# A change to a kernel

A Trainium2 kernel in raw Bass. Each change is traced through the code before it is run; then its result is given, and at the end why.

## The inputs

From the reference program:

~~~python
D_MODEL = 1024
BATCH = 1
SEQ = 256
DEPTH = 2
MLA_HEADS = 8
MLA_NOPE = 64
MLA_ROPE = 32
MLA_V = 64
MLA_Q_RANK = 768
MLA_KV_RANK = 256
DSA_HEADS = 4
DSA_DIM = 64
IDX_HEADS = 8
IDX_DIM = 32
DSA_TOPK_MAX = 256
RET_HEADS = 4
RET_DK = 64
RET_DV = 64
RET_CHUNK = 128
D_FF = 4 * D_MODEL
ROPE_THETA = 10000.0
EPS = 1e-6
Q_BLOCK = 128
MIX_WIDTH = MLA_HEADS * MLA_V + DSA_HEADS * DSA_DIM + RET_HEADS * RET_DV
MLA_COLS = (MLA_Q_RANK, MLA_KV_RANK, MLA_ROPE)
DSA_COLS = (DSA_HEADS * DSA_DIM, DSA_DIM, DSA_DIM, IDX_HEADS * IDX_DIM, IDX_DIM, IDX_HEADS)
RET_COLS = (RET_HEADS * RET_DK, RET_HEADS * RET_DK, RET_HEADS * RET_DV, RET_HEADS * RET_DV)
SPLITS = MLA_COLS + DSA_COLS + RET_COLS
IN_WIDTH = sum(SPLITS)
DEPTH_2 = 1
ATT_PATTERNS = ((128, 1), (512, 4), (2048, 16))
N_ATT_GROUPS = 3
HEADS_PER_GROUP = 4
ATT_HEADS = N_ATT_GROUPS * HEADS_PER_GROUP
HEAD_DIM = 64
ATT_WIDTH = ATT_HEADS * HEAD_DIM
ATT_OUT_WIDTH = HEADS_PER_GROUP * HEAD_DIM
RWKV_HEADS = 8
def setup_inputs(seed=0):
    out = dict(first_inputs(seed))
    for name, value in second_inputs(seed + 1).items():
        if name != "x":
            out[name + "_2"] = value
    return out
def setup_inputs(seed=0):
    import zlib
    import numpy as np
    out = dict(_drawn_inputs(seed))
    spreads = {}
    factors = {'q_norm_gain_2': 3.31,
     'k_norm_gain_2': 5.541,
     'rwkv_ln_b_2': 4.073,
     'b_group_router_2': 56.13,
     'b_expert_router_2': 3.072}
    for name, (base, spread) in spreads.items():
        noise = np.random.default_rng([zlib.crc32(name.encode()), seed]).standard_normal(out[name].shape)
        drawn = base * np.exp(spread * noise) if base else spread * noise
        out[name] = jnp.asarray(drawn.astype(out[name].dtype))
    for name, factor in factors.items():
        out[name] = (out[name] * factor).astype(out[name].dtype)
    return out
~~~

## The kernel

This version passes the check below. Parts that the changes do not touch are left out, as marked.

~~~python
from contextlib import ExitStack
import numpy as np
import concourse.bass as bass
import concourse.mybir as mybir
from concourse.alu_op_type import AluOpType as ALU
F32 = mybir.dt.float32
F32R = mybir.dt.float32r
ACT = mybir.ActivationFunctionType
AX = mybir.AxisListType
def col_blocks(width):
    return [(c, min(512, width - c)) for c in range(0, width, 512)]
P = 128
SEQ, D = 256, 1024
T = SEQ // P
KD = D // P
# ... lines 16 to 18 left out
MLA_H, NOPE, ROPE, MLA_V = 8, 64, 32, 64
QK = NOPE + ROPE
Q_RANK, KV_RANK = 768, 256
DSA_H, DSA_E = 4, 64
IDX_H, IDX_E = 8, 32
TOPK = min(256, SEQ // 4)
RET_H, RET_E = 4, 64
D_FF = 4 * D
IN_COLUMNS = (("cq", Q_RANK), ("ckv", KV_RANK), ("kr", ROPE), ("aq", DSA_H * DSA_E), ("ak", DSA_E), ("av", DSA_E), ("qi", IDX_H * IDX_E),
# ... lines 28 to 39 left out
RW_H, RW_E = 8, 64
# ... lines 41 to 45 left out
EG, EPG, D_EXP = 4, 8, 512
NE = EG * EPG
# ... lines 48 to 50 left out
LEVELS = [2 ** i for i in range(1, 7)]
G_MIX, G_QKV, G_MLP, G_RET, N_GAIN = 0, 8, 16, 24, 26
SLOT = 4096
# ... lines 54 to 63 left out
        self.full, self.read = full, {"A": read_act, "V": read_dve}
        self.u, last, cnt = {}, {}, {"A": 0, "V": 0}
        for stage, i, bank, eng in plan:
# ... lines 67 to 71 left out
        self.n, self.cnt = len(self.u), cnt
class UnitView:
    def __init__(self, units, eng, psum, turn=None):
        self.U, self.e, self.ps, self.turn = units, eng, psum, turn
# ... lines 76 to 81 left out
    def bank(self, key):
        banks = self.U.u[key][1]
        return self.ps[:, banks[0]:banks[-1] + 1, :].rearrange("p b w -> p (b w)")
    def begin(self, key):
        prev = self.U.u[key][4]
        for eng in "AV":
            self._wait_count(eng, max((c for e, c in prev if e == eng), default=0))
        return self.bank(key)
# ... lines 90 to 93 left out
    def finish(self, key, ins):
        self.issued += 1
        assert self.U.u[key][0] == self.issued, (key, self.issued)
        ins.then_inc(self.U.full, 1)
    def wait_full(self, key):
        if self.U.u[key][0] > self.seen["full"]:
            self.seen["full"] = self.U.u[key][0]
            self.e.wait_ge(self.U.full, self.full_count(key))
        return self.bank(key)
    def emptied_by(self, key, ins, eng):
        n, bank, want, idx, _ = self.U.u[key]
# ... lines 105 to 112 left out
class RoundUnits:
    def __init__(self, full, read_act, read_dve, plan):
        self.full, self.read = full, {"A": read_act, "V": read_dve}
        self.u, cnt, last = {}, {"A": 0, "V": 0}, {}
        for key, bank, eng in plan:
            cnt[eng] += 1
            last[bank] = (eng, cnt[eng])
        self.cnt, self.n = dict(cnt), len(plan)
        seen, cnt = {}, {"A": 0, "V": 0}
        for key, bank, eng in plan:
            cnt[eng] += 1
            before = (*seen[bank], 0) if bank in seen else (*last[bank], 1)
            self.u[key] = (len(self.u) + 1, bank, eng, cnt[eng], before)
            seen[bank] = (eng, cnt[eng])
class RoundView:
    def __init__(self, units, eng, psum, body):
        self.U, self.e, self.ps, self.body = units, eng, psum, body
    def bank(self, key):
        return self.ps[:, self.U.u[key][1], :]
    def full_at(self, key, ago=0):
        return (self.body + (1 - ago)) * self.U.n + self.U.u[key][0]
    def begin(self, key):
        eng, idx, ago = self.U.u[key][4]
        self.e.wait_ge(self.U.read[eng], (self.body + (1 - ago)) * self.U.cnt[eng] + idx)
        return self.bank(key)
    def finish(self, key, ins):
        ins.then_inc(self.U.full, 1)
    def wait_full(self, key, ago=0):
        self.e.wait_ge(self.U.full, self.full_at(key, ago))
        return self.bank(key)
    def emptied_by(self, key, ins):
        ins.then_inc(self.U.read[self.U.u[key][2]], 1)
    def wait_emptied(self, key, ago=0):
        _, _, eng, idx, _ = self.U.u[key]
        self.e.wait_ge(self.U.read[eng], (self.body + (1 - ago)) * self.U.cnt[eng] + idx)
class Signal:
    def __init__(self, sem, per_turn):
        self.sem, self.per_turn = sem, per_turn
    def wait(self, eng, k, turn=None):
# ... lines 152 to 164 left out
        self.per, self.last = per, held
class SplitWeights:
# ... lines 167 to 182 left out
    def wait_loaded(self, eng, j, turn):
        mine = [i for i in range(self.n) if i % self.raws == j % self.raws]
        eng.wait_ge(self.loaded[j % self.raws], turn * (16 * len(mine)) + 16 * (mine.index(j) + 1))
    def wait_hi(self, eng, j, turn):
        eng.wait_ge(self.hi, turn * self.n + j + 1)
    def wait_lo(self, eng, j, turn, ago=0):
        order = self.lo_order[self.pieces[j][1]]
        eng.wait_ge(self.lo[self.pieces[j][1]], (turn + (self.looped - ago)) * len(order) + order.index(j) + 1)
    def wait_raw_free(self, eng, j, turn):
        ago, i = self.held_before(j, self.raws)
        if self.looped or not ago:
            self.wait_lo(eng, i, turn, ago)
    def wait_split_free(self, view, j, turn):
# ... lines 196 to 199 left out
        if unit is None:
            view.e.wait_ge(self.used, (turn + (self.looped - ago)) * len(self.used_order) + self.used_order.index(i) + 1)
        elif ago:
            view.e.wait_ge(self.U.full, turn * self.U.n + self.U.u[unit][0])
# ... lines 204 to 207 left out
GROUPS = [(True, t, (h, h + 2)) for t in range(T) for h in range(2)] + \
# ... lines 209 to 211 left out
IDX_UNITS = [(t, (h, h + 4)) for t in range(T) for h in range(IDX_H // 2)]
RET_UNITS = [(t, s, h) for t, s in ((0, 0), (1, 0), (1, 1)) for h in range(2)]
# ... lines 214 to 319 left out
def in_columns(w):
    ends = np.cumsum([0] + [n for _, n in IN_COLUMNS])
    at = {name: slice(ends[i], ends[i + 1]) for i, (name, _) in enumerate(IN_COLUMNS)}
# ... lines 323 to 338 left out
def piece_offsets(pieces, shape):
    at, out = 0, {}
    for name, _, _ in pieces:
        out[name] = at
        at += shape(name)[0] * shape(name)[1]
    return out, at
# ... lines 345 to 350 left out
EPT = 2
MOE_SLOTS = 3 * EPT
SLOTS_E = 64
PASSES = SEQ // SLOTS_E
# ... lines 355 to 360 stand in the diff
    for h in range(2):
        plan += [(("gate", h), 4, "A"), (("up", h), 5, "V"), (("hT", h), 4, "A"), (("gt", h), 6, "A"),
                 (("y", h, 0), 5, "V"), (("y", h, 1), 7, "V")]
    return plan + [(("gx", i), bank, "V") for i, bank in enumerate(GATHER_BANKS)]
def shape_tables():
# ... lines 366 to 370 left out
    for dim in (ROPE, DSA_E):
# ... lines 372 to 379 left out
    before, mid = (i[:, None] <= i[None, :]), (i < P // 2)[:, None]
# ... lines 381 to 403 left out
    c["places"] = np.tile(np.arange(SLOTS_E), (P, 1))
# ... lines 405 to 417 left out
def offsets(tables, names):
    at, out = 0, {}
# ... lines 420 to 423 left out
def program(nc, io, out):
    tables = shape_tables()
    with ExitStack() as ctx:
        def sb(name, words, rows=P):
            return ctx.enter_context(nc.sbuf_tensor(name, [rows, words], F32))
        def sem(name):
            return ctx.enter_context(nc.semaphore(name))
# ... lines 431 to 442 left out
        gains2 = sb("gains2", 3 * KD)
        stat = sb("stat", 96)
        stat2 = sb("stat2", 224)
        turns_i = ctx.enter_context(nc.sbuf_tensor("turns_i", [P, 2], mybir.dt.int32))
        rows_low = ctx.enter_context(nc.sbuf_tensor("rows_low", [P, T, D], F32R))
        with ExitStack() as first_block:
            def first_sb(name, shape, dtype=F32R):
                return first_block.enter_context(nc.sbuf_tensor(name, [P] + shape, dtype))
            arena1 = first_sb("arena1", [20368], F32)
            dsa_mask = first_sb("dsa_mask", [T, SEQ])
            eye_r = first_sb("eye_rounded", [P])
# ... lines 454 to 459 left out
        with ExitStack() as moe_rounded:
            moe_rounded.enter_context(nc.sbuf_tensor("under_y", [P, 29572], F32))
            y_parts = moe_rounded.enter_context(nc.sbuf_tensor("y_parts", [P, 2, D], F32R))
        with ExitStack() as moe_rounded:
            moe_rounded.enter_context(nc.sbuf_tensor("under_take", [P, 20784], F32))
            takeT = moe_rounded.enter_context(nc.sbuf_tensor("takeT", [P, SEQ], F32R))
        with ExitStack() as moe_rounded:
            moe_rounded.enter_context(nc.sbuf_tensor("under_rows", [P, 15936], F32))
            rows_high = moe_rounded.enter_context(nc.sbuf_tensor("rows_high", [P, T, D], F32R))
            moe_rounded.enter_context(nc.sbuf_tensor("under_pair", [P, 320], F32))
            take_pair = moe_rounded.enter_context(nc.sbuf_tensor("take_pair", [P, T, 2 * EPT, SLOTS_E], F32R))
        arena2 = sb("arena2", 29572)
        with ExitStack() as projections:
            def second_sb(name, shape, dtype=F32R):
                return projections.enter_context(nc.sbuf_tensor(name, [P] + shape, dtype))
# ... lines 475 to 481 left out
        psum = ctx.enter_context(nc.psum_tensor("psum", [P, 8, 512], F32))
# ... lines 483 to 485 left out
        def first(name):
# ... lines 487 to 502 left out
        qTm = area(12176, MLA_H * SEQ).rearrange("p (h s) -> p h s", h=MLA_H)
        kTm = area(14224, MLA_H * SEQ).rearrange("p (h s) -> p h s", h=MLA_H)
        dsaT = area(16272, 3 * SEQ).rearrange("p (c s) -> p c s", c=3)
        retT = area(17040, 4 * SEQ).rearrange("p (c s) -> p c s", c=4)
# ... lines 507 to 575 left out
        xe_pair = area(12352, 2 * KD * P).rearrange("p (j k n) -> p k j n", j=2, k=KD)
# ... lines 577 to 580 left out
        give = [area(18816 + 256 * j, T * P).rearrange("p (t j n) -> p t j n", t=T, j=EPT) for j in range(2)]
        gate_rows = area(19328, SEQ)
        place, gate_tab = (area(19584 + 272 * j, PASSES * NE * T + EPT * T).rearrange("p (e t) -> p e t", t=T) for j in range(2))
# ... lines 584 to 586 left out
        fullest = stat2[:, 192:196]
        turns_f = stat2[:, 196:197]
# ... lines 589 to 604 left out
        LW = SplitWeights(layer_pieces(), LU, raw_loaded, sem("weights_hi"), {"P": sem("weights_lo_pool"), "V": sem("weights_lo_dve")},
# ... lines 606 to 628 left out
        PW = SplitWeights(second_pieces(), SU, raw2_loaded, sem("weights2_hi"), {"P": sem("weights2_lo"), "V": sem("weights2_lo_dve")},
# ... lines 630 to 666 left out
        gate_ready = sem("gate_ready")
        EU = RoundUnits(sem("moe_unit_full"), sem("moe_emptied_act"), sem("moe_emptied_dve"), moe_plan())
        moe_loaded = [sem(f"moe_loaded{s}") for s in range(MOE_SLOTS)]
# ... lines 670 to 676 stand in the diff
        y_zero = sem("y_zero")
        FU = Units(sem("final_unit_full"), sem("final_emptied_act"), sem("final_emptied_dve"), [("acc", 2 * t + c, 2 * t + c, "VA"[t]) for c in range(2) for t in range(T)])
        def second_weight(name):
# ... lines 680 to 684 left out
            return io["w_out_2"][0, :, b * 512:b * 512 + 512].rearrange("(k p) n -> p k n", p=P), KD, 512
# ... lines 686 to 688 left out
        def second_slot(name):
            _, k, w = second_weight(name)
# ... lines 691 to 697 left out
        def piece_words(W, j):
            _, k, w = layer_weight(W.pieces[j][0], 0) if W is LW else second_piece(W.pieces[j][0])
            return k * w
        def split_low(W, eng, j, turn):
            n = piece_words(W, j)
            W.wait_hi(eng, j, turn)
# ... lines 704 to 716 left out
        def _(sp):
            sp.dma_start(shared_c[:], io["shared_c"]).then_inc(shared_loaded, 16)
            for l in range(DEPTH):
                for j, (name, _, _) in enumerate(LW.pieces):
                    LW.wait_raw_free(sp, j, l)
                    src, k, w = layer_weight(name, l)
                    sp.dma_start(LW.raw(j, k * w), src).then_inc(raw_loaded[j % RAWS], 16)
# ... lines 724 to 728 left out
            for j, (name, _, _) in enumerate(PW.pieces):
# ... lines 730 to 732 left out
                src, k, w = second_piece(name)
                sp.dma_start(PW.raw(j, k * w), src).then_inc(raw2_loaded[j % RAWS2], 16)
# ... lines 735 to 761 left out
            for name, _ in SW.blocks:
                s = SW.where[name][0]
                src, k, w = second_weight(name)
                sp.dma_start(slot(s, k * w).rearrange("p (k n) -> p k n", k=k), src).then_inc(slot_loaded[s], 16)
            def matrices(first_expert):
                for i, w in enumerate(("w_expert_gate_2", "w_expert_up_2", "w_expert_down_2")):
                    for j in range(EPT):
                        yield moe_slot[EPT * i + j], io[w][first_expert + j], EPT * i + j
# ... lines 770 to 774 left out
            for load in loads:
                units.wait_full(load[-1])
                if load is loads[0]:
# ... lines 778 to 782 left out
                    sp.wait_ge(xn2_low, 2)
                if load[0] == "R":
                    sp.dma_start(resident[load[1]], kept[load[1]]).then_inc(resident_loaded[load[1]], 16)
# ... lines 786 to 812 stand in the diff
                cols = slice(c * 512, (c + 1) * 512)
                sp.dma_start(out[0].rearrange("(t p) d -> p t d", p=P)[:, :, cols], y_out[:, :, cols]).then_inc(out_stored, 16)
            sp.wait_ge(out_stored, 32)
        def bridge(pe, units, key, n):
            bank = units.begin(key)
            for _ in range(n):
                pe.matmul(bank[:, 0:SEQ], ident, shared("causal")[:, 0:SEQ], start=True, stop=True)
        def transposes(pe, units, stage, src, js=range(4)):
# ... lines 821 to 833 left out
        def token_major(pe, units, key, lhs, w, ks=None):
            n, k = w.shape[2], w.shape[1]
            ks = ks or range(k)
# ... lines 837 to 842 left out
        def _(pe):
            def split_products(W, units, h, weight, turn):
# ... lines 845 to 848 left out
                def arrived(name):
                    j = W.index[name]
                    _, k, w = weight(name)
                    W.wait_lo(pe, j, turn)
                    return [W.part(j, which, k * w).rearrange("p (k n) -> p k n", k=k) for which in range(2)]
                def read(name, ins):
                    if W.pieces[W.index[name]][2] is None:
                        ins.then_inc(W.used, 1)
                def part(stage, name, cols, first_k, first, last, h=h, last_read=True):
                    w = arrived(name)
                    nk = w[0].shape[1]
# ... lines 860 to 870 left out
            pe.sem_inc(LU.full, LU.n)
            pe.sem_inc(LW.used, len(LW.used_order))
# ... lines 873 to 875 left out
            with pe.Fori(0, DEPTH) as l:
                units = UnitView(LU, pe, psum, l)
                product, arrived, read, part = split_products(LW, units, hTp, lambda name: layer_weight(name, l), l)
# ... lines 879 to 887 left out
                def retention_out(t):
                    bank = units.begin(("retO", t))
                    for h in range(RET_H):
                        mine = [i for i, u in enumerate(RET_UNITS) if (u[0], u[2]) == (t, h % 2)]
                        for i in mine:
                            s = RET_UNITS[i][1]
                            ins = pe.matmul(bank[:, h * RET_E:(h + 1) * RET_E], ret_s[i][:, h // 2 * P:(h // 2 + 1) * P],
                                            proj[:, s, C_RV + h * RET_E:C_RV + (h + 1) * RET_E],
                                            start=(i == mine[0]), stop=(i == mine[-1]))
                    units.finish(("retO", t), ins)
                def index_scores(units_of):
                    for i in units_of:
                        t, heads = IDX_UNITS[i]
                        bank, nk = units.begin(("idxS", i)), (t + 1) * P
                        for j, h in enumerate(heads):
                            r = slice(IDX_E * (h % 4), IDX_E * (h % 4 + 1))
# ... lines 904 to 922 stand in the diff
                    for c in range(len(GROUPS[g][2]) * (GROUPS[g][1] + 1)):
                        ins = pe.transpose(bank[:, c * P:(c + 1) * P], scores[g % 2][:, c * P:(c + 1) * P], ident)
                    units.finish(("PT", g), ins)
                def attend_values(g):
                    dsa, t, heads = GROUPS[g]
                    units.wait_emptied(("PT", g))
                    bank = units.begin(("O", g))
                    for j, h in enumerate(heads):
                        for s in range(t + 1):
                            c = j * (t + 1) + s
                            v = proj[:, s, C_AV:C_AV + DSA_E] if dsa else kv[:, s, h, NOPE:NOPE + MLA_V]
# ... lines 934 to 936 left out
                def turn_mix(j):
                    bank = units.begin(("mixT", j))
                    src = (mix_mla, mix_rest)[j // 2]
# ... lines 940 to 996 left out
                for t in range(T):
                    bank = units.begin(("retT", t))
                    for c in range(4):
                        ins = pe.transpose(bank[:, c * P:(c + 1) * P], proj[:, t, C_RQ + c * P:C_RQ + (c + 1) * P], ident)
# ... lines 1001 to 1018 stand in the diff
                retention_out(0)
                project_q(2, 0)
                turn_probs(0)
                turn_probs(1)
# ... lines 1023 to 1030 stand in the diff
                project_kv(1)
                turn_probs(2)
                turn_probs(3)
# ... lines 1034 to 1132 left out
            _, _, _, part2 = split_products(PW, units, hTp2, second_piece, 0)
# ... lines 1134 to 1190 left out
            for i in range(NA + 2):
                if i < NA:
                    t, hg = ATT_UNITS[i]
                    bank, nk = units.begin(("S", i)), (t + 1) * P
# ... lines 1195 to 1225 left out
            def turn_rw(js):
                for j in js:
                    t, src = j // 4, (bufA, bufB, bufK, bufR)[j % 4]
# ... lines 1229 to 1253 left out
            for t in range(T):
# ... lines 1255 to 1263 left out
                last = len(LEVELS) - 1
                for i in range(len(LEVELS)):
# ... lines 1266 to 1279 left out
                    for par in range(2):
                        n, m = 2 * t + par, core[par]
                        units.wait_emptied(("X", 8 * n + i), *([("TT", 8 * n + i)] if i else []))
# ... lines 1283 to 1346 left out
            def project_out2(t, c, ks):
                if ks[0] % 4 == 0:
                    units.wait_emptied(("mixT", 2 * t + ks[0] // 4))
# ... lines 1350 to 1410 left out
            def give_back(halves_, last=False):
                for c in halves_:
                    for t in range(T):
                        for part in range(2):
                            ins = pe.matmul(final.bank(("acc", 2 * t + c)), takeT[:, t * P:(t + 1) * P], y_parts[:, part, c * 512:(c + 1) * 512],
                                            start=False, stop=(last and part == 1))
                        if last:
# ... lines 1418 to 1420 left out
            pe.wait_ge(take_ready, 1)
            for i, bank in enumerate(GATHER_BANKS):
# ... lines 1423 to 1429 stand in the diff
                    if (at, s) in RESIDENT:
                        j = RESIDENT[at, s]
# ... lines 1432 to 1439 stand in the diff
                    give_back(range(2))
                for i, stage in enumerate(("gate", "up")):
                    if last and stage == "up":
                        give_rows_before()
                    w = [arrived(EPT * i + j, KD) for j in range(EPT)]
                    bank = units.begin((stage, h))
# ... lines 1446 to 1453 stand in the diff
                units.wait_emptied(("up", h))
                bank = units.begin(("hT", h))
                for f in range(D_EXP // P):
# ... lines 1457 to 1475 stand in the diff
                        bank = units.begin(("gx", i))
                        units.finish(("gx", i), gather(i, bank))
            first_body = written_out(pe)
            with pe.Fori(0, first_body) as body:
                for h in range(2):
                    turn(body, h)
            for at in WRITTEN_OUT:
                turn(first_body + (at - WRITTEN_OUT[0]) // 2, at % 2, at)
            units = RoundView(EU, pe, psum, first_body + (len(WRITTEN_OUT) // 2 - 1))
# ... lines 1485 to 1509 left out
        def high_transposed(act, units, stage, gain, h, ready, js=range(4)):
            for j in js:
                bank = units.wait_full((stage, j))
                for kk in range(2):
                    k, g = 2 * j + kk, gain(2 * j + kk)
                    src = bank[:, kk * SEQ:(kk + 1) * SEQ]
                    ins = act.activation(h[:, 0, k, :], src, ACT.Copy, **({} if g is None else {"scale": g}))
                ins.then_inc(ready.sem, 1)
        def low_transposed(dve, units, stage, nth, gain, h, ready, turn, js=range(4), before=0):
            for i, j in enumerate(js):
                bank = units.wait_full((stage, j))
                ready.wait(dve, 4 * nth + before + i + 1, turn)
                for kk in range(2):
                    k, g = 2 * j + kk, gain(2 * j + kk)
                    src, hi, lo = bank[:, kk * SEQ:(kk + 1) * SEQ], h[:, 0, k, :].bitcast(F32), h[:, 1, k, :]
# ... lines 1525 to 1529 left out
        def high_parts(act, W, units, turn):
            done = [0]
            def split_high(n):
                for j in range(done[0], min(n + 1, W.n)):
                    w = piece_words(W, j)
                    W.wait_loaded(act, j, turn)
                    W.wait_split_free(units, j, turn)
# ... lines 1537 to 1540 left out
        def _(act):
            act.dma_start(gains[:], io["gains"][0]).then_inc(gains_loaded, 16)
            act.dma_start(gains2[:, 0:3 * KD], io["gains2"]).then_inc(gains2_loaded, 16)
            act.wait_ge(consts_set, 1)
            with act.Fori(0, DEPTH) as l:
# ... lines 1546 to 1565 left out
                def rectify(units_of):
                    for i in units_of:
                        t, heads = IDX_UNITS[i]
                        bank, n = units.wait_full(("idxS", i)), len(heads) * (t + 1) * P
# ... lines 1570 to 1572 left out
                def exponentials(g):
                    nk = (GROUPS[g][1] + 1) * P
                    bank = units.wait_full(("S", g))
# ... lines 1576 to 1581 left out
                    act.sem_inc(probs_ready.sem, 1)
# ... lines 1583 to 1594 left out
                for t in range(T):
                    bank = units.wait_full(("dsaT", t))
# ... lines 1597 to 1623 left out
                for t in range(T):
                    bank = units.wait_full(("retT", t))
# ... lines 1626 to 1643 left out
                act.activation(ret_rstd, ret_var, ACT.Sqrt, bias=eps_c, scale=1.0 / RET_E).then_inc(ret_std_ready.sem, 1)
# ... lines 1645 to 1652 left out
                for j in range(4):
                    bank = units.wait_full(("mlaT", 4 + j))
                    dst = kTm[0:NOPE, 4 * (j % 2):4 * (j % 2) + 4, j // 2 * P:(j // 2 + 1) * P]
# ... lines 1656 to 1740 left out
            for j in range(6):
                dst = (qT, kT)[j // 3][:, 2 * (j % 3):2 * (j % 3) + 2, :].rearrange("p c s -> p (c s)")
                empty(("qkT", j), dst, 512)
            act.wait_ge(preproc_done, 1)
            for i in range(NA + 1):
# ... lines 1746 to 1754 left out
                if i < NA:
                    n = GRP * (ATT_UNITS[i][0] + 1) * P
                    act.wait_ge(att_max, i + 1)
                    act.activation(att_s[i % 2][:, 0:n], units.wait_full(("S", i))[:, 0:n], ACT.Exp,
# ... lines 1759 to 1761 left out
                    act.sem_inc(att_exp, 1)
# ... lines 1763 to 1811 left out
            units.wait_full(("rank", T))
            act.wait_ge(fills_ready, 1)
# ... lines 1814 to 1820 stand in the diff
                    bank = units.wait_full(("y", h, c), ago)
                    act.activation(y_parts[:, 0, c * 512:(c + 1) * 512], bank, ACT.Copy, scale=gate_slot).then_inc(y_high, 1)
            bodies = act.value_load(turns_i[0:1, 0:1], min_val=TURNS // 2, max_val=TURNS // 2 * PASSES)
            with act.Fori(0, bodies) as body:
                units = RoundView(EU, act, psum, body)
# ... lines 1826 to 1859 left out
        def _(pool):
            pool.sem_inc(LW.lo["P"], len(LW.lo_order["P"]))
            pool.sem_inc(pool_started, 1)
            pool.wait_ge(x_loaded, 16)
            pool.sem_inc(x_done.sem, 2 * T)
            for l in range(DEPTH):
# ... lines 1866 to 1886 left out
                rotate(pool, *halves(heads_of(C_RQ, C_RV, RET_E)), *angles(RET_E), pool_tmp).then_inc(ret_roped.sem, 1)
# ... lines 1888 to 1904 left out
            for n, (t, par) in enumerate(CORE):
# ... lines 1906 to 1910 left out
                pool.tensor_tensor(m["TT"], m["TT"], eye, ALU.add).then_inc(core_start, 1)
        @block.vector
        def _(dve):
# ... lines 1914 to 1916 left out
            dve.sem_inc(LW.lo["V"], len(LW.lo_order["V"]))
# ... lines 1918 to 1921 left out
            dve.tensor_tensor(gains2[:, 2 * KD:3 * KD], gains2[:, 2 * KD:3 * KD], gains2[:, 0:KD], ALU.mult).then_inc(gain_product, 1)
            for l in range(DEPTH):
# ... lines 1924 to 1936 left out
                def index_scores(t):
                    nk = (t + 1) * P
# ... lines 1939 to 1957 left out
                def select_keys(t, rounds):
                    nk = (t + 1) * P
# ... lines 1960 to 1969 left out
                def negative_max(g):
                    dsa, t, heads = GROUPS[g]
                    nk, nh = (t + 1) * P, len(heads)
                    bank = units.wait_full(("S", g))[:, 0:nh * nk].rearrange("p (h k) -> p h k", h=nh)
# ... lines 1974 to 1982 left out
                def attend_out(g):
                    dsa, t, heads = GROUPS[g]
                    bank, nh = units.wait_full(("O", g)), len(heads)
                    step = heads[1] - heads[0]
                    dst = (mix_rest if dsa else mix_mla)[:, t, 0:512].rearrange("p (h e) -> p h e", e=MLA_V)
# ... lines 1988 to 2020 left out
                dve.tensor_scalar(rstd[:, 0:T], rstd[:, 0:T], QK ** -0.5, None, ALU.mult).then_inc(rstd_q_ready.sem, 1)
# ... lines 2022 to 2026 left out
                    units.emptied_by(("retS", i), dve.tensor_tensor(
                        ret_s[i].rearrange("p (h s) -> p h s", h=2), bank[:, 0:2 * P].rearrange("p (h s) -> p h s", h=2),
                        decay[:, t - s, h0:RET_H:2, :], ALU.mult), "V")
# ... lines 2030 to 2254 left out
            for i in range(NA + 2):
                if i < NA:
                    t, hg = ATT_UNITS[i]
                    nk = (t + 1) * P
                    m = rowmax[:, i % 2:i % 2 + 1]
                    dve.tensor_reduce(m, units.wait_full(("S", i))[:, 0:GRP * nk], AX.X, ALU.max)
# ... lines 2261 to 2281 left out
            def head_norm(t, step):
# ... lines 2283 to 2294 left out
                elif step == 2:
                    dve.tensor_reduce(var, sq, AX.X, add).then_inc(gn_ss, 1)
# ... lines 2297 to 2311 left out
            def gate_rw(u):
# ... lines 2313 to 2317 left out
                dve.tensor_tensor(a, a, g, add).then_inc(mixed, 1)
            every = lambda name: second(name).unsqueeze(1).to_broadcast([P, PAIRS, P])
            for t in range(T):
                for par in range(2):
# ... lines 2322 to 2325 left out
                    for name, dst, mask in (("NT", "NT", "minus_strict"), ("N", "T", "minus_level1"), ("Mak", "Mak", "minus_strict"),
                                            ("Mrb", "Mrb", "incl"), ("Mrk", "Mrk", "incl")):
                        bank = four((name, n))
                        units.emptied_by((name, n), dve.tensor_tensor(m[dst], bank, every(mask), mul), "V")
                        if n == 0 and name == "Mrb":
                            gate_att(1)
                        if name == "N":
                            dve.drain()
                            dve.sem_inc(core_masked, 1)
# ... lines 2335 to 2339 left out
                        units.emptied_by(key, dve.tensor_tensor(core[par]["X"], bank, level, mul), "V")
# ... lines 2341 to 2346 left out
                        units.emptied_by(key, dve.tensor_tensor(a, bank, a, add), "V")
                    if t == 1:
                        head_norm(0, i)
                if t:
                    dve.sem_inc(o_ready, 1)
# ... lines 2352 to 2358 left out
                    units.emptied_by(key, dve.tensor_copy(bufA[:, t, 4 * RW_E * i:4 * RW_E * (i + 1)], bank), "V")
# ... lines 2360 to 2374 left out
            dve.sem_inc(o_ready, 1)
# ... lines 2376 to 2385 left out
            def inverse_root(t):
# ... lines 2387 to 2389 left out
                dve.sem_inc(rstd2_ready, 1)
# ... lines 2391 to 2434 left out
            dve.tensor_tensor(shifted_g, glog, best.unsqueeze(2).to_broadcast([P, T, EG]), sub).then_inc(route_max, 1)
# ... lines 2436 to 2464 left out
            places = second("places")
            def take_rows(turn):
# ... lines 2467 to 2469 left out
                for t in range(T):
                    for j in range(2 * EPT):
                        at, g = place_now[:, j, t:t + 1], gate_now[:, j, t:t + 1]
                        dve.tensor_scalar(take_pair[:, t, j, :], places, at, None, ALU.is_equal)
                        ins = dve.tensor_scalar(give[j // EPT][:, t, j % EPT, :], places, at, g, ALU.is_equal, mul)
                return ins
            for t in range(T):
                dve.tensor_scalar(place[:, 0:NE, t], taken[:, t, :], -1.0, None, add)
            dve.drain()
            for t in range(T):
# ... lines 2480 to 2485 stand in the diff
            dve.tensor_scalar(best, diff, 1.0, None, add)
            dve.drain()
            dve.tensor_tensor(total, total, best, mul)
# ... lines 2489 to 2493 left out
            dve.tensor_tensor(hot1, hot1, first1.unsqueeze(2).to_broadcast([P, T, EPG]), mul)
            dve.tensor_tensor(hot2, hot2, second1.unsqueeze(2).to_broadcast([P, T, EPG]), mul)
            dve.drain()
            dve.tensor_tensor(hot1, hot1, hot2, add)
            dve.drain()
            for t in range(T):
                for q_ in range(PASSES):
                    dve.tensor_tensor(gate_tab[:, q_ * NE:(q_ + 1) * NE, t].rearrange("p (g e) -> p g e", g=EG), spread_g(t), spread_e(hot1, t), mul)
# ... lines 2502 to 2531 stand in the diff
                units.wait_emptied(("gate", h))
                units.emptied_by(("up", h), dve.tensor_tensor(hid, bank, silu_g, mul))
                units.wait_emptied(("gt", h))
                if h == 1 and not last:
                    units.wait_full(("gt", 1))
                    take_rows(body * 2 + 2).then_inc(take_ready, 1)
                for c in range(2):
                    bank = units.wait_full(("y", h, c))
                    dve.wait_ge(y_high, body * 4 + (2 * h + c + 1))
# ... lines 2541 to 2547 left out
            first_body = written_out(dve)
# ... lines 2549 to 2590 left out
~~~

## The check

Each version is built for the chip and then run in the instruction-level simulator with its race detector on. The run must end, and the outputs must be finite and agree with the reference within bounds. A version can fail by a data race, a semaphore race, a deadlock, NaN or inf, wrong values, a read of memory that it has not written, or a refusal by the build. The simulator fills memory that was never written with NaN and refuses most reads of bytes that still belong to an earlier tile.

## Change 1, to the kernel above

~~~diff
--- before.py
+++ after.py
@@ -355,6 +355,8 @@
 TURNS = NE // EPT
 RESIDENT = {(TURNS // 2, 0): 0, (TURNS // 2 + 2, 0): 1, (TURNS // 2 + 4, 0): 2, (TURNS // 2 + 6, 0): 3}
 WRITTEN_OUT = range(TURNS // 2, TURNS)
+FIRST_PARTS = (4, 2, 4)
+LAST_PARTS = (2, 2, 4)
 GATHER_BANKS = (4, 6, 5, 7)
 def moe_plan():
     plan = []
@@ -670,7 +672,10 @@
         resident_loaded = [sem(f"resident_loaded{j}") for j in range(4)]
         fills_ready = sem("fills_ready")
         taken_ready = sem("taken_ready")
-        places_ready = sem("places_ready")
+        turns_ready, first_given = sem("turns_ready"), sem("first_given")
+        part_done = sem("part_done")
+        part_loaded = [sem(f"part_loaded{i}") for i in range(MOE_SLOTS)]
+        last_loaded = [sem(f"last_loaded{i}") for i in range(MOE_SLOTS)]
         take_ready = sem("take_ready")
         first_gathered = sem("first_gathered")
         y_high = sem("y_high")
@@ -786,27 +791,49 @@
                 else:
                     dst, src, s = first_turn[load[0]]
                     sp.dma_start(dst, src).then_inc(moe_loaded[s], 16)
-            sp.wait_ge(places_ready, 1)
+            sp.wait_ge(turns_ready, 1)
             stage_of = lambda s, half: (("gate", half), ("up", half), ("y", half, 1))[s // EPT]
             def next_matrices(first_expert, read, half):
                 for dst, src, s in matrices(first_expert):
                     if s % EPT == 0:
                         read.wait_full(stage_of(s, half))
                     sp.dma_start(dst, src).then_inc(moe_loaded[s], 16)
-            next_matrices(EPT, RoundView(EU, sp, psum, 0), 0)
+            first = RoundView(EU, sp, psum, 0)
+            freed = 0
+            for i, parts in enumerate(FIRST_PARTS):
+                n = SLOT // parts
+                for q_ in range(parts):
+                    if q_ < parts - 1:
+                        freed += 1
+                        sp.wait_ge(part_done, freed)
+                    else:
+                        first.wait_full(stage_of(EPT * i, 0))
+                    for dst, src, s in list(matrices(EPT))[EPT * i:EPT * (i + 1)]:
+                        arrived = part_loaded[s] if q_ < parts - 1 else moe_loaded[s]
+                        sp.dma_start(dst[:, q_ * n:(q_ + 1) * n], src[:, q_ * n:(q_ + 1) * n]).then_inc(arrived, 16)
             with sp.Fori(1, written_out(sp)) as body:
                 next_matrices(body % (TURNS // 2) * (2 * EPT), RoundView(EU, sp, psum, body - 1), 1)
                 next_matrices(body % (TURNS // 2) * (2 * EPT) + EPT, RoundView(EU, sp, psum, body), 0)
             first_body = written_out(sp)
-            for turn in WRITTEN_OUT:
+            def wait_slot_free(turn, s):
+                before = turn - 2 if (turn - 1, s) in RESIDENT else turn - 1
+                ahead = before // 2 - WRITTEN_OUT[0] // 2
+                read = RoundView(EU, sp, psum, first_body + max(ahead, 0))
+                read.wait_full(stage_of(s, before % 2), int(ahead < 0))
+            for turn in WRITTEN_OUT[:-1]:
                 for dst, src, s in matrices(turn * EPT):
                     if (turn, s) in RESIDENT:
                         continue
-                    before = turn - 2 if (turn - 1, s) in RESIDENT else turn - 1
-                    ahead = before // 2 - WRITTEN_OUT[0] // 2
-                    read = RoundView(EU, sp, psum, first_body + max(ahead, 0))
-                    read.wait_full(stage_of(s, before % 2), int(ahead < 0))
+                    wait_slot_free(turn, s)
                     sp.dma_start(dst, src).then_inc(moe_loaded[s], 16)
+            for i, parts in enumerate(LAST_PARTS):
+                n = SLOT // parts
+                for q_ in range(parts):
+                    for dst, src, s in list(matrices((TURNS - 1) * EPT))[EPT * i:EPT * (i + 1)]:
+                        if q_ == 0:
+                            wait_slot_free(TURNS - 1, s)
+                        arrived = last_loaded[s] if q_ < parts - 1 else moe_loaded[s]
+                        sp.dma_start(dst[:, q_ * n:(q_ + 1) * n], src[:, q_ * n:(q_ + 1) * n]).then_inc(arrived, 16)
             stored = UnitView(FU, sp, psum)
             for c in range(2):
                 stored.wait_emptied(*(("acc", 2 * t + c) for t in range(T)))
@@ -904,19 +931,30 @@
                             ins = pe.matmul(bank[:, j * nk:(j + 1) * nk], idxT[r, h // 4, t * P:(t + 1) * P],
                                             idxT[r, 2, 0:nk], start=True, stop=True)
                         units.finish(("idxS", i), ins)
-                def attend_scores(g):
+                def masked_bank(g):
                     dsa, t, heads = GROUPS[g]
                     bank, nk = units.begin(("S", g)), (t + 1) * P
                     hidden = dsa_mask[:, t, 0:nk] if dsa else causal_r[:, T * P - nk:T * P]
-                    for j, h in enumerate(heads):
-                        if dsa:
-                            r = slice(DSA_E * (h % 2), DSA_E * (h % 2 + 1))
-                            qT_, kT_ = dsaT[r, h // 2, t * P:(t + 1) * P], dsaT[r, 2, 0:nk]
-                        else:
-                            qT_, kT_ = qTm[0:QK, h, t * P:(t + 1) * P], kTm[0:QK, h, 0:nk]
-                        pe.matmul(bank[:, j * nk:(j + 1) * nk], qT_, kT_, start=True, stop=False)
-                        ins = pe.matmul(bank[:, j * nk:(j + 1) * nk], eye_r[:], hidden, start=False, stop=True)
-                    units.finish(("S", g), ins)
+                    pe.matmul(bank[:, 0:len(heads) * nk].rearrange("p (h k) -> p h k", k=nk), eye_r[:],
+                              hidden.unsqueeze(1).to_broadcast([P, len(heads), nk]), start=True, stop=False)
+                    return bank
+                def add_scores(g, j, bank):
+                    dsa, t, heads = GROUPS[g]
+                    h, nk = heads[j], (t + 1) * P
+                    if dsa:
+                        r = slice(DSA_E * (h % 2), DSA_E * (h % 2 + 1))
+                        qT_, kT_ = dsaT[r, h // 2, t * P:(t + 1) * P], dsaT[r, 2, 0:nk]
+                    else:
+                        qT_, kT_ = qTm[0:QK, h, t * P:(t + 1) * P], kTm[0:QK, h, 0:nk]
+                    return pe.matmul(bank[:, j * nk:(j + 1) * nk], qT_, kT_, start=False, stop=(j == len(heads) - 1))
+                def attend_scores(*groups):
+                    banks = [masked_bank(g) for g in groups]
+                    last = len(GROUPS[groups[0]][2]) - 1
+                    for j in range(last + 1):
+                        for g, bank in zip(groups, banks):
+                            ins = add_scores(g, j, bank)
+                            if j == last:
+                                units.finish(("S", g), ins)
                 def turn_probs(g):
                     probs_ready.wait(pe, g + 1, l)
                     bank = units.begin(("PT", g))
@@ -1001,18 +1039,20 @@
                     units.finish(("retT", t), ins)
                 project_q(0, 1)
                 units.wait_emptied(*(("retT", t) for t in range(T)))
-                for i, (t, s, h0) in enumerate(RET_UNITS):
-                    bank = units.begin(("retS", i))
-                    r = slice(RET_E * h0, RET_E * (h0 + 1))
-                    for j, h in enumerate((h0, h0 + 2)):
-                        ins = pe.matmul(bank[:, j * P:(j + 1) * P], retT[r, 2 + h // 2, s * P:(s + 1) * P],
-                                        retT[r, h // 2, t * P:(t + 1) * P], start=True, stop=True)
-                    units.finish(("retS", i), ins)
+                for i in range(0, len(RET_UNITS), 2):
+                    t, s, _ = RET_UNITS[i]
+                    pair = [(i + h0, h0, units.begin(("retS", i + h0))) for h0 in range(2)]
+                    for j in range(2):
+                        for u, h0, bank in pair:
+                            r = slice(RET_E * h0, RET_E * (h0 + 1))
+                            ins = pe.matmul(bank[:, j * P:(j + 1) * P], retT[r, 2 + j, s * P:(s + 1) * P],
+                                            retT[r, j, t * P:(t + 1) * P], start=True, stop=True)
+                            if j:
+                                units.finish(("retS", u), ins)
                 project_q(1, 0)
                 units.wait_emptied(*(("dsaT", t) for t in range(T)))
                 mask_ready.wait(pe, 1, l)
-                attend_scores(0)
-                attend_scores(1)
+                attend_scores(0, 1)
                 project_q(1, 1)
                 units.wait_emptied(*(("retS", i) for i in range(len(RET_UNITS))))
                 units.wait_emptied(("proj", 5 * T), ("proj", 5 * T + 1))
@@ -1023,8 +1063,7 @@
                 retention_out(1)
                 project_q(2, 1)
                 mask_ready.wait(pe, 2, l)
-                attend_scores(2)
-                attend_scores(3)
+                attend_scores(2, 3)
                 project_kv(0)
                 attend_values(0)
                 attend_values(1)
@@ -1423,7 +1462,7 @@
                 gather(i, psum[:, bank, :]).then_inc(first_gathered, 1)
             pe.sem_inc(EU.full, EU.n)
             pe.wait_ge(y_zero, 1)
-            pe.wait_ge(places_ready, 1)
+            pe.wait_ge(turns_ready, 1)
             def turn(body, h, at=None):
                 units, last = RoundView(EU, pe, psum, body), at == TURNS - 1
                 def arrived(s, k):
@@ -1432,8 +1471,23 @@
                         pe.wait_ge(resident_loaded[j], 16)
                         return resident[j].rearrange("p (k n) -> p k n", k=k)
                     kept_before = sum(r == s and t < at for t, r in RESIDENT) if at else 0
-                    pe.wait_ge(moe_loaded[s], body * 32 + (16 * h + 16 - 16 * kept_before))
+                    if at is None and h == 1:
+                        pe.wait_ge(part_loaded[s], 16 * (FIRST_PARTS[s // EPT] - 1))
+                    if not last:
+                        pe.wait_ge(moe_loaded[s], body * 32 + (16 * h + 16 - 16 * kept_before))
                     return moe_slot[s].rearrange("p (k n) -> p k n", k=k)
+                def part_arrived(i, k, ks):
+                    parts = LAST_PARTS[i]
+                    if last and k * parts % ks == 0:
+                        for s in range(EPT * i, EPT * (i + 1)):
+                            if k * parts // ks < parts - 1:
+                                pe.wait_ge(last_loaded[s], 16 * (k * parts // ks + 1))
+                            else:
+                                kept_before = sum(r == s and t < at for t, r in RESIDENT)
+                                pe.wait_ge(moe_loaded[s], body * 32 + (16 * h + 16 - 16 * kept_before))
+                def part_read(i, k, ks, ins):
+                    if (k + 1) * FIRST_PARTS[i] % ks == 0 and k + 1 < ks:
+                        ins.then_inc(part_done, 1)
                 def give_rows_before():
                     units.wait_emptied(("gt", 1 - h), 1 - h)
                     units.wait_emptied(("y", 1 - h, 1), 1 - h)
@@ -1446,8 +1500,10 @@
                     for k in range(KD):
                         if h == 0 and stage == "gate" and k % 2 == 0:
                             units.wait_emptied(("gx", k // 2), 1)
+                        part_arrived(i, k, KD)
                         for j in range(EPT):
                             ins = pe.matmul(bank[half(j), :], xe[h][:, k, half(j)], w[j][:, k, :], start=(k == 0), stop=(k == KD - 1))
+                        part_read(i, k, KD, ins)
                     units.finish((stage, h), ins)
                 if not last:
                     give_rows_before()
@@ -1457,19 +1513,23 @@
                     ins = pe.transpose(bank[:, f * P:(f + 1) * P], hid[:, f * P:(f + 1) * P], ident)
                 units.finish(("hT", h), ins)
                 bank = units.begin(("gt", h))
+                pe.wait_ge(first_given, 1)
                 for i, a in enumerate((give[h], take[h].bitcast(F32))):
                     for t in range(T):
                         ins = pe.transpose(bank[:, i * SEQ + t * P:i * SEQ + (t + 1) * P], a[:, t, :, :].rearrange("p j n -> p (j n)"), ident)
                 units.finish(("gt", h), ins)
                 w = [arrived(2 * EPT + j, D_EXP // P) for j in range(EPT)]
                 units.wait_emptied(("hT", h))
-                for c in range(2):
-                    bank = units.begin(("y", h, c))
-                    for f in range(D_EXP // P):
+                banks = [units.begin(("y", h, c)) for c in range(2)]
+                for f in range(D_EXP // P):
+                    part_arrived(2, f, D_EXP // P)
+                    for c, bank in enumerate(banks):
                         for j in range(EPT):
                             ins = pe.matmul(bank[half(j), :], hidT[:, f, half(j)], w[j][:, f, c * 512:(c + 1) * 512],
                                             start=(f == 0), stop=(f == D_EXP // P - 1))
-                    units.finish(("y", h, c), ins)
+                        if f == D_EXP // P - 1:
+                            units.finish(("y", h, c), ins)
+                    part_read(2, f, D_EXP // P, ins)
                 if h == 1 and not last:
                     pe.wait_ge(take_ready, body + 2)
                     for i in range(len(GATHER_BANKS)):
@@ -1814,7 +1874,7 @@
             act.activation(takeT[:].rearrange("p (t n) -> p t n", t=T), zeros.unsqueeze(1).to_broadcast([P, T, P]), ACT.Copy)
             act.activation(y_parts[:].rearrange("p i (k n) -> p (i k) n", n=P), zeros.unsqueeze(1).to_broadcast([P, 2 * KD, P]),
                            ACT.Copy).then_inc(y_zero, 1)
-            act.wait_ge(places_ready, 1)
+            act.wait_ge(turns_ready, 1)
             act.sem_inc(EU.read["A"], EU.cnt["A"])
             def high_rows(units, h, ago):
                 for c in range(2):
@@ -2480,6 +2540,22 @@
                 for j in range(2 * EPT):
                     ins = dve.tensor_scalar(take_pair[:, t, j, :], places, place[:, j, t:t + 1], None, ALU.is_equal)
             ins.then_inc(take_ready, 1)
+            for q_ in range(1, PASSES):
+                dve.tensor_scalar(fullest[:, q_:q_ + 1], fullest[:, 0:1], q_ * SLOTS_E + 0.5, float(TURNS // 2), ALU.is_gt, mul)
+            dve.drain()
+            dve.tensor_reduce(turns_f, fullest[:, 1:PASSES], AX.X, add)
+            dve.drain()
+            dve.tensor_scalar(turns_i[:, 0:1], turns_f, float(TURNS // 2), None, add)
+            dve.tensor_scalar(turns_i[:, 1:2], turns_f, float(TURNS // 2 - len(WRITTEN_OUT) // 2), None, add)
+            dve.drain()
+            dve.sem_inc(turns_ready, 1)
+            def gathered(i, bank):
+                norm2 = gains2[:, KD + 2 * i:KD + 2 * i + 2].unsqueeze(2).unsqueeze(3).to_broadcast([P, 2, 2, P])
+                return dve.tensor_tensor(xe_pair[:, 2 * i:2 * i + 2, :, :], bank.rearrange("p (k j n) -> p k j n", k=2, j=2), norm2, mul)
+            dve.sem_inc(EU.read["V"], EU.cnt["V"] - len(GATHER_BANKS))
+            for i, bank in enumerate(GATHER_BANKS):
+                dve.wait_ge(first_gathered, i + 1)
+                gathered(i, psum[:, bank, :]).then_inc(EU.read["V"], 1)
             dve.wait_ge(route_exp, 1)
             dve.tensor_reduce(total, shifted_g, AX.X, add)
             dve.wait_ge(pair_exp, 1)
@@ -2502,30 +2578,15 @@
             dve.drain()
             for t in range(T):
                 for j in range(2 * EPT):
-                    dve.tensor_scalar(give[j // EPT][:, t, j % EPT, :], places, place[:, j, t:t + 1], gate_tab[:, j, t:t + 1], ALU.is_equal, mul)
+                    ins = dve.tensor_scalar(give[j // EPT][:, t, j % EPT, :], places, place[:, j, t:t + 1], gate_tab[:, j, t:t + 1], ALU.is_equal, mul)
+            ins.then_inc(first_given, 1)
             for t in range(T):
                 for q_ in range(1, PASSES):
                     dve.tensor_scalar(place[:, q_ * NE:(q_ + 1) * NE, t], taken[:, t, :], -1.0 - q_ * SLOTS_E, None, add)
             dve.memset(place[:, PASSES * NE:, :], -1.0)
             dve.memset(gate_tab[:, PASSES * NE:, :], 0.0)
-            for q_ in range(1, PASSES):
-                dve.tensor_scalar(fullest[:, q_:q_ + 1], fullest[:, 0:1], q_ * SLOTS_E + 0.5, float(TURNS // 2), ALU.is_gt, mul)
-            dve.drain()
-            dve.tensor_reduce(turns_f, fullest[:, 1:PASSES], AX.X, add)
-            dve.drain()
-            dve.tensor_scalar(turns_i[:, 0:1], turns_f, float(TURNS // 2), None, add)
-            dve.tensor_scalar(turns_i[:, 1:2], turns_f, float(TURNS // 2 - len(WRITTEN_OUT) // 2), None, add)
-            dve.drain()
-            dve.sem_inc(places_ready, 1)
-            dve.wait_ge(places_ready, 1)
-            def gathered(i, bank):
-                norm2 = gains2[:, KD + 2 * i:KD + 2 * i + 2].unsqueeze(2).unsqueeze(3).to_broadcast([P, 2, 2, P])
-                return dve.tensor_tensor(xe_pair[:, 2 * i:2 * i + 2, :, :], bank.rearrange("p (k j n) -> p k j n", k=2, j=2), norm2, mul)
-            for i, bank in enumerate(GATHER_BANKS):
-                dve.wait_ge(first_gathered, i + 1)
-                gathered(i, psum[:, bank, :])
-            dve.drain()
-            dve.sem_inc(EU.read["V"], EU.cnt["V"])
+            dve.drain()
+            dve.wait_ge(turns_ready, 1)
             def turn(body, h, at=None):
                 units, last = RoundView(EU, dve, psum, body), at == TURNS - 1
                 bank = units.wait_full(("up", h))
~~~

### Trace

1. Hunks in order.
 - Constants `FIRST_PARTS = (4, 2, 4)` and `LAST_PARTS = (2, 2, 4)`.
 - Semaphores: `places_ready` becomes `turns_ready`, with new `first_given`, `part_done`, `part_loaded[6]` and `last_loaded[6]`.
 - SP: turn 1 and turn 15 weights load in column parts of the six `moe_slot`s.
 - PE attention: the mask goes first over the whole bank, and two groups interleave.
 - PE retention scores: units interleave in pairs.
 - PE expert turns: part waits, `part_done` increments, a `first_given` wait, and both y banks (5, 7) open together.
 - ACT: waits on the renamed semaphore.
 - DVE: the turn counts and first gather move ahead of the gate arithmetic, `first_given` is raised on `give`, and the old block goes.

2. Turn 1 loads: can a part overwrite weights turn 0 still needs? A slot holds 4096 words. For gate, n = 1024, which is two k of 512. `part_read` fires where `(k + 1) * FIRST_PARTS[i] % ks == 0 and k + 1 < ks`: k = 1, 3, 5 for gate (3), k = 3 for up (1), f = 0, 1, 2 for down (3). SP's `freed` runs 1..3, 4, 5..7, and last parts wait for the whole stage through `first.wait_full`. The increment sits on the last matmul of the part, after both j, and the Trainium skill's TensorE page says matmuls complete in program order. Turn 0 alone supplies exactly 7; later turns overshoot harmlessly.

3. Arrival of those parts: `part_loaded[s]` receives 3, 1 or 3 DMAs, and PE waits `16 * (FIRST_PARTS[s // EPT] - 1)`, that is 48, 16 or 48. This is the whole sum, so any mixture of increments must include all of them. `moe_loaded[s]` gets one increment of 16, reaching 32 for body 0, h = 1. The count agrees with `body * 32 + 16 * h + 16`. At later bodies `part_loaded` keeps its value. This closes on the full total.

4. Last turn, at = 15, h = 1. `arrived` skips the `moe_loaded` wait and `part_arrived` takes over. Gate: k = 0 waits `last_loaded` 16, k = 4 waits `moe_loaded`. Up is the same. Down has ks = 4 and parts = 4: f = 0 waits `last_loaded[4]` and `[5]` at 16, f = 1 at 32, f = 2 at 48, f = 3 on `moe_loaded`. For s = 0, `kept_before` is 4 and the value drops by 64, matching the four skipped resident loads.

5. How does SP raise `last_loaded[4]`? For i = 2, `n = 1024`, q_ = 0, 1, 2 each do `sp.dma_start(dst[:, q_ * n:(q_ + 1) * n], ...).then_inc(arrived, 16)` with `arrived = last_loaded[s]`. The only wait in that loop is `if q_ == 0: wait_slot_free(...)`. So three DMAs are in flight on one semaphore with nothing between them. Is value 16 then proof that part 0 landed?

6. The Trainium skill's DMA page states that a DMA's 16 increments come from engines that finish independently, that completion is not FIFO per issuing engine, and that with two DMAs in flight on one semaphore a wait for the first's count can pass on the second's early increments. With 128 partitions, k = 16: fifteen engines finishing part 0 plus one finishing part 1 make 16 while one engine's eight partitions of part 0 are stale. PE then reads `w[j][:, 0, ...]` at f = 0. The wait for 32 has the same flaw with part 2. Only 48 is sound. Gate and up, with one DMA on `last_loaded`, are sound. The down slots are therefore a wait that different increments can meet, and nothing printed closes it.

7. Masked scores: `bank[:, 0:len(heads) * nk]` is at most 512 fp32, one bank; the moving operand is a broadcast of `hidden` with step 0, both operands F32R as before. The mask product's `start=True` clears the bank's `has_written` bits and its write sets them over the whole `0:len(heads) * nk`, so the score products add with `start=False` everywhere they land. The sum is the same two terms. Row tiles 0:64 and 64:128 alternate between the groups' banks; whether ("S", 0) and ("S", 1) have separate banks is in plan lines left out. `finish` is called in the old order, g then g + 1. The retention pairs have the same shape: `h0` picks the row tile, j picks `retT` chunk, as `h // 2` did, and RET_UNITS order (t, s, 0), (t, s, 1) gives u = i + h0.

8. Both y banks at once: bank 5 was last held by up, bank 7 by gx 3 or the earlier y; `begin` waits for those, none of which is a later unit. Each j writes its own half, starting at f = 0, and finishes run y0 then y1. SP's `("y", half, 1)` remains the last reader.

9. DVE gather moved: cnt["V"] is 6 + 4 = 10. `sem_inc(EU.read["V"], 6)` and then one `then_inc` per `gathered` gives 7..10. PE's `wait_emptied(("gx", k // 2), 1)` at body 0 waits 7 + k // 2, reached only after that `xe_pair` write completes. `begin` for gate, bank 4, waits 7 likewise; up, bank 5, waits 9. The increments come in order from one engine. Whether `xe_pair`'s area is free this early depends on areas left out.

10. `turns_ready`: `turns_i` is written, drained, then signalled; PE, ACT and SP wait on it before loading the counts. The writer of `fullest[:, 0:1]` is in a left-out line, so its place relative to the moved read cannot be confirmed. `give` moved behind `first_given`: its increment rides on the last `tensor_scalar`, and PE waits before transposing. DVE reaches it without needing PE beyond `first_gathered`, which PE raises before any such wait, so no cycle forms. The `place` writes for passes 1 and up still precede the drain before the turns.

11. Weighing: turn accounting, the gather and the score reordering close on printed lines apart from the unseen plan and areas. The shared `last_loaded[4]` and `last_loaded[5]`, waited at 16 and 32 with three DMAs outstanding, remain open. Values would probably be right on a benign schedule, but the race detector examines ordering, not luck. The forecast is a semaphore race at the last turn's down product.

Verdict before the run: it fails with a semaphore race (chance of passing: 22 in 100).

### Result

The version failed with a semaphore race.

~~~text
SemaphoreRace: PE (I-5818) waits for semaphore $233 last_loaded4 >= 16, which can be met by SP (I-690) (incremented it to 16) and also by SP (I-695) (incremented it to 48): on hardware the wait may pass after either.
~~~

## Trying a fix

Steps 5 and 6 found this: `last_loaded4 >= 16` is the wait at f = 0 of turn 15, and I-690 and I-695 are two of the three DMAs on it. Waits at 16 and 32, on `last_loaded[5]` too, need one semaphore per down part. A stage's two experts can share it, because PE needs both and can wait for their total, 32. That takes five semaphores instead of six.

~~~diff
--- before.py
+++ after.py
@@ -676,5 +676,5 @@
         part_done = sem("part_done")
         part_loaded = [sem(f"part_loaded{i}") for i in range(MOE_SLOTS)]
-        last_loaded = [sem(f"last_loaded{i}") for i in range(MOE_SLOTS)]
+        last_loaded = [[sem(f"last_loaded{i}_{q_}") for q_ in range(parts - 1)] for i, parts in enumerate(LAST_PARTS)]
         take_ready = sem("take_ready")
         first_gathered = sem("first_gathered")
@@ -833,5 +833,5 @@
                         if q_ == 0:
                             wait_slot_free(TURNS - 1, s)
-                        arrived = last_loaded[s] if q_ < parts - 1 else moe_loaded[s]
+                        arrived = last_loaded[i][q_] if q_ < parts - 1 else moe_loaded[s]
                         sp.dma_start(dst[:, q_ * n:(q_ + 1) * n], src[:, q_ * n:(q_ + 1) * n]).then_inc(arrived, 16)
             stored = UnitView(FU, sp, psum)
@@ -1482,5 +1482,5 @@
                         for s in range(EPT * i, EPT * (i + 1)):
                             if k * parts // ks < parts - 1:
-                                pe.wait_ge(last_loaded[s], 16 * (k * parts // ks + 1))
+                                pe.wait_ge(last_loaded[i][k * parts // ks], 16 * EPT)
                             else:
                                 kept_before = sum(r == s and t < at for t, r in RESIDENT)
~~~

Each entry of `last_loaded` now receives exactly two DMAs of 16, and PE waits for 32, so no later part can fill in for a missing engine. The last part still counts on `moe_loaded[s]`, unchanged. The `part_loaded` waits already ask for full totals. Two semaphore groups shrink to five in all, so no limit is approached. What remains is a hidden second fault in left-out areas, such as the early gather's `xe_pair` or the plan's banks. Chance of passing: 84 in 100.

The patched version passed the check.

The pass confirms that one semaphore per stage and part, waited at its full total of 32, removes the race; the patched version was not run on a chip. It cures the fault and keeps every part load. No overlap is lost, since the loop over both slots already ran before the matmuls. The forecast's "Two semaphore groups shrink to five in all" is false: `last_loaded` goes from six to five, `part_loaded` stays at six.

## Why change 1 failed

The deciding rule is in the Trainium skill's DMA page: a DMA's 16 increments come from engines that finish independently, so a partial count on a semaphore with several DMAs in flight does not show which has landed. Before the change each matrix of turn 15 came as one DMA on `moe_loaded[s]`, issued only after the slot's last reader. By the same page, the failing version on a chip could have its matmul read stale weights (not run).

The trace in hindsight. Steps 5 and 6 decided it and hold: step 5 found the unguarded DMAs, and step 6 showed that a later part can fill the count. Step 3 holds as well, with waits of 48, 16 and 48 on full totals; the patched version keeps them and passed.

Steps 7, 9 and 10 left doubts on unprinted lines: the banks of the score units, the area under `xe_pair`, the writer of `fullest`. The patched version leaves those parts alone and passed the check, so none of them is a fault that the check finds.

To carry over. When one DMA is cut into parts whose consumer waits part by part, check that no semaphore waited on at a partial count has another part's DMA in flight that was issued without a wait for the part before it. A wait for the full total, one semaphore per part, or issuing each part's DMA only after the wait for the part before it makes the count show what has landed.
